# PEER value phase: two untransported tail blocks, spread-out weighing and sort, one accumulation stream with the fallback inside it, and retuned block limits

A Trainium2 kernel in Tile, reviewed for correctness before it was run.

## The reference

~~~python
import jax, jax.numpy as jnp
from jax import lax
import numpy as np
D_MODEL = 2048
BATCH = 1
SEQ = 256
DEPTH = 1
CHUNK = 64
Q_BLOCK = 128
D_CONV = D_MODEL // 2
CONV_GROUPS = 8
CONV_K = 3
QK_NOPE = 128
QK_ROPE = 64
V_HEAD = 128
MLA_HEADS = (D_MODEL // 2) // V_HEAD
D_ATTN_OUT = MLA_HEADS * V_HEAD
Q_LORA = D_MODEL // 4
KV_LORA = D_MODEL // 4
ROPE_THETA = 10000.0
D_MIX = D_CONV + D_ATTN_OUT
IN_SPLIT_SIZES = (D_CONV, D_CONV, D_CONV, Q_LORA, KV_LORA, QK_ROPE)
IN_COLS = sum(IN_SPLIT_SIZES)
PEER_HEADS = 8
PEER_N_KEYS = 128
PEER_N_EXPERTS = PEER_N_KEYS * PEER_N_KEYS
PEER_QDIM = 256
PEER_TOPK = 16
PEER_TOKEN_BLOCK = 128
N_MOD = 6
EPS = 1e-6
NEG_INF = -1e30
kernel_name = 'hybrid_conv_mla_peer_adaln_block'
def rms_norm(x, g):
    x32 = x.astype(jnp.float32)
    y = x32 * lax.rsqrt(jnp.mean(x32 * x32, axis=-1, keepdims=True) + EPS)
    return (y * g.astype(jnp.float32)).astype(x.dtype)
def group_rms_norm(x, g, n_groups):
    shp = x.shape
    xg = x.reshape(shp[:-1] + (n_groups, shp[-1] // n_groups)).astype(jnp.float32)
    y = xg * lax.rsqrt(jnp.mean(xg * xg, axis=-1, keepdims=True) + EPS)
    return (y.reshape(shp) * g.astype(jnp.float32)).astype(x.dtype)
def rope_tables(seq, dim):
    inv = 1.0 / (ROPE_THETA ** (jnp.arange(0, dim, 2, dtype=jnp.float32) / dim))
    ang = jnp.arange(seq, dtype=jnp.float32)[:, None] * inv[None, :]
    return jnp.cos(ang), jnp.sin(ang)
def apply_rope(x, cos, sin):
    x32 = x.astype(jnp.float32)
    x1, x2 = jnp.split(x32, 2, axis=-1)
    out = jnp.concatenate([x1 * cos - x2 * sin, x2 * cos + x1 * sin], axis=-1)
    return out.astype(x.dtype)
def short_conv_mixer(b_gate, c_gate, h, conv_w):
    z = c_gate * h
    seq = z.shape[1]
    zp = jnp.pad(z, ((0, 0), (CONV_K - 1, 0), (0, 0)))
    y = conv_w[0] * zp[:, 0:seq]
    for k in range(1, CONV_K):
        y = y + conv_w[k] * zp[:, k:k + seq]
    return b_gate * y
def mla_attention(q_lat, kv_lat, k_rope_raw, g_q_lat, w_uq, g_kv_lat, w_ukv):
    bsz, seq, _ = q_lat.shape
    q = (rms_norm(q_lat, g_q_lat) @ w_uq).reshape(bsz, seq, MLA_HEADS, QK_NOPE + QK_ROPE)
    q_nope, q_rope = q[..., :QK_NOPE], q[..., QK_NOPE:]
    kv = (rms_norm(kv_lat, g_kv_lat) @ w_ukv).reshape(bsz, seq, MLA_HEADS, QK_NOPE + V_HEAD)
    k_nope, v = kv[..., :QK_NOPE], kv[..., QK_NOPE:]
    cos, sin = rope_tables(seq, QK_ROPE)
    q_rope = apply_rope(q_rope, cos[None, :, None, :], sin[None, :, None, :])
    k_rope = apply_rope(k_rope_raw, cos[None], sin[None])
    scale = (QK_NOPE + QK_ROPE) ** -0.5
    chunk_id = jnp.arange(seq) // CHUNK
    outs = []
    for blk in range(seq // Q_BLOCK):
        q0, q1 = blk * Q_BLOCK, (blk + 1) * Q_BLOCK
        s = (jnp.einsum('bqhd,bkhd->bhqk', q_nope[:, q0:q1], k_nope[:, :q1])
             + jnp.einsum('bqhr,bkr->bhqk', q_rope[:, q0:q1], k_rope[:, :q1])).astype(jnp.float32) * scale
        mask = chunk_id[None, :q1] <= chunk_id[q0:q1, None]
        s = jnp.where(mask, s, NEG_INF)
        p = jax.nn.softmax(s, axis=-1).astype(v.dtype)
        outs.append(jnp.einsum('bhqk,bkhd->bqhd', p, v[:, :q1]))
    o = jnp.concatenate(outs, axis=1)
    return o.reshape(bsz, seq, D_ATTN_OUT)
def peer_ffn(h, w_q, sub_keys, u_tab, v_tab):
    bsz, seq, d = h.shape
    q = (h @ w_q).reshape(bsz, seq, PEER_HEADS, 2, PEER_QDIM // 2)
    scores = jnp.einsum('bshpd,hpnd->bshpn', q, sub_keys).astype(jnp.float32)
    top_v, top_i = lax.top_k(scores, PEER_TOPK)
    cand = top_v[..., 0, :, None] + top_v[..., 1, None, :]
    cand = cand.reshape(bsz, seq, PEER_HEADS, PEER_TOPK * PEER_TOPK)
    best_v, best_i = lax.top_k(cand, PEER_TOPK)
    i1 = jnp.take_along_axis(top_i[..., 0, :], best_i // PEER_TOPK, axis=-1)
    i2 = jnp.take_along_axis(top_i[..., 1, :], best_i % PEER_TOPK, axis=-1)
    expert = i1 * PEER_N_KEYS + i2
    gate = jax.nn.softmax(best_v, axis=-1).astype(h.dtype)
    n_sel = PEER_HEADS * PEER_TOPK
    n_blk = (bsz * seq) // PEER_TOKEN_BLOCK
    hb = h.reshape(n_blk, PEER_TOKEN_BLOCK, d)
    eb = expert.reshape(n_blk, PEER_TOKEN_BLOCK, n_sel)
    gb = gate.reshape(n_blk, PEER_TOKEN_BLOCK, n_sel)
    def token_block(args):
        hx, ids, g = args
        u = u_tab[ids]
        a = jnp.einsum('td,tnd->tn', hx, u)
        act = jax.nn.gelu(a, approximate=False) * g
        return jnp.einsum('tn,tnd->td', act, v_tab[ids])
    out = lax.map(token_block, (hb, eb, gb))
    return out.reshape(bsz, seq, d)
def setup_inputs(seed: int = 0) -> dict:
    key = jax.random.key(seed)
    ks = jax.random.split(key, 20)
    f32 = jnp.float32
    nrm = lambda k, shape, s: jax.random.normal(k, shape, f32) * s
    gain = lambda k, shape: 1.0 + 0.02 * jax.random.normal(k, shape, f32)
    L = DEPTH
    return {
        'x': jax.random.normal(ks[0], (BATCH, SEQ, D_MODEL), f32),
        'c': jax.random.normal(ks[1], (BATCH, D_MODEL), f32),
        'w_ada': nrm(ks[2], (L, D_MODEL, N_MOD * D_MODEL), 0.5 * D_MODEL ** -0.5),
        'b_ada': nrm(ks[3], (L, N_MOD * D_MODEL), 0.02),
        'g_norm_mix': gain(ks[4], (L, D_MODEL)),
        'w_in': nrm(ks[5], (L, D_MODEL, IN_COLS), D_MODEL ** -0.5),
        'conv_w': nrm(ks[6], (L, CONV_K, D_CONV), CONV_K ** -0.5),
        'g_q_lat': gain(ks[7], (L, Q_LORA)),
        'w_uq': nrm(ks[8], (L, Q_LORA, MLA_HEADS * (QK_NOPE + QK_ROPE)), Q_LORA ** -0.5),
        'g_kv_lat': gain(ks[9], (L, KV_LORA)),
        'w_ukv': nrm(ks[10], (L, KV_LORA, MLA_HEADS * (QK_NOPE + V_HEAD)), KV_LORA ** -0.5),
        'g_out_conv': gain(ks[11], (L, D_CONV)),
        'g_out_attn': gain(ks[12], (L, D_ATTN_OUT)),
        'w_out': nrm(ks[13], (L, D_MIX, D_MODEL), D_MIX ** -0.5),
        'g_norm_ffn': gain(ks[14], (L, D_MODEL)),
        'peer_w_q': nrm(ks[15], (L, D_MODEL, PEER_HEADS * PEER_QDIM), D_MODEL ** -0.5),
        'peer_sub_keys': nrm(ks[16], (L, PEER_HEADS, 2, PEER_N_KEYS, PEER_QDIM // 2), (PEER_QDIM // 2) ** -0.5),
        'peer_u': nrm(ks[17], (L, PEER_N_EXPERTS, D_MODEL), D_MODEL ** -0.5),
        'peer_v': nrm(ks[18], (L, PEER_N_EXPERTS, D_MODEL), PEER_HEADS ** -0.5),
        'g_final': gain(ks[19], (D_MODEL,)),
    }
def reference(x, c, w_ada, b_ada, g_norm_mix, w_in, conv_w, g_q_lat, w_uq, g_kv_lat, w_ukv,
              g_out_conv, g_out_attn, w_out, g_norm_ffn, peer_w_q, peer_sub_keys, peer_u, peer_v, g_final):
    split_at = np.cumsum(IN_SPLIT_SIZES)[:-1].tolist()
    c_act = jax.nn.silu(c)
    for l in range(DEPTH):
        mod = c_act @ w_ada[l] + b_ada[l]
        sh_m, sc_m, gt_m, sh_f, sc_f, gt_f = [m[:, None, :] for m in jnp.split(mod, N_MOD, axis=-1)]
        h = rms_norm(x, g_norm_mix[l]) * (1 + sc_m) + sh_m
        proj = h @ w_in[l]
        b_g, c_g, h_c, q_lat, kv_lat, k_rope_raw = jnp.split(proj, split_at, axis=-1)
        conv_out = short_conv_mixer(b_g, c_g, h_c, conv_w[l])
        attn_out = mla_attention(q_lat, kv_lat, k_rope_raw, g_q_lat[l], w_uq[l],
                                 g_kv_lat[l], w_ukv[l])
        merged = jnp.concatenate([group_rms_norm(conv_out, g_out_conv[l], CONV_GROUPS),
                                  group_rms_norm(attn_out, g_out_attn[l], MLA_HEADS)], axis=-1)
        x = x + gt_m * (merged @ w_out[l])
        h2 = rms_norm(x, g_norm_ffn[l]) * (1 + sc_f) + sh_f
        x = x + gt_f * peer_ffn(h2, peer_w_q[l], peer_sub_keys[l], peer_u[l], peer_v[l])
    return rms_norm(x, g_final)
_drawn_inputs = setup_inputs
def setup_inputs(seed=0):
    import zlib
    import numpy as np
    out = dict(_drawn_inputs(seed))
    spreads = {}
    factors = {'g_norm_mix': 6.227,
     'g_q_lat': 8.0,
     'g_kv_lat': 8.0,
     'g_out_conv': 53.746,
     'g_out_attn': 21.419,
     'g_norm_ffn': 24.758,
     'g_final': 24.733}
    for name, (base, spread) in spreads.items():
        noise = np.random.default_rng([zlib.crc32(name.encode()), seed]).standard_normal(out[name].shape)
        drawn = base * np.exp(spread * noise) if base else spread * noise
        out[name] = __import__('jax').numpy.asarray(drawn.astype(out[name].dtype))
    for name, factor in factors.items():
        out[name] = (out[name] * factor).astype(out[name].dtype)
    return out
~~~

## The kernel before

This version passed the check below.

Parts that the change does not touch are left out, as marked.

~~~python
from contextlib import ExitStack
import numpy as np
import concourse.bass as bass
import concourse.tile as tile
from concourse import mybir
from concourse._compat import with_exitstack
F32 = mybir.dt.float32
F32R = mybir.dt.float32r
BF = mybir.dt.bfloat16
U32 = mybir.dt.uint32
I32 = mybir.dt.int32
AF = mybir.ActivationFunctionType
ALU = mybir.AluOpType
AX = mybir.AxisListType
PSUM = bass.MemoryType.PSUM
DRAM = bass.MemoryType.DRAM
D = 2048
T = 256
NC_ = D // 128
EPS = 1e-6
NEG = -1e30
HEADS = 8
PHEADS = 8
TOPK = 16
NBLK = 128
UPART = 64
WRAW = 3
ARBUFS = 0
S2BUFS = 7
SIDE = 3.3
HPP = 60
HPU = 100
HPV = 0
T0_TO = 81
T1_FROM = 28
T1_TO = 111
SORT_SIDE = 3.0
ADA_STEPS = (3, 3, 2)
ADA_LAST = (0, 1, 1)
PACE = (48 - sum(ADA_LAST)) / 43.0
ADA_PE = (2, 3, 6, 7, 10, 13)
ABLK = 8
TB = 16
VEC = {}
_off = 0
for _n, _w in (("c", 16), ("b_ada", 80), ("g_norm_mix", 16), ("g_norm_ffn", 16), ("conv_w", 24),
               ("g_q_lat", 4), ("g_kv_lat", 4), ("g_out_conv", 8), ("g_out_attn", 8)):
    VEC[_n] = _off
    _off += _w
NVEC = _off
class Halves:
    def __init__(self, parts):
        self.parts = parts
    def __getitem__(self, key):
        return self.parts[key[1] // 8][:, key[1] % 8]
def AGENDA(attend, conv_norm):
    return {
        3: [lambda: attend(0, 0)],
        5: [lambda: attend(1, 0)],
        7: [lambda: attend(1, 2)],
        9: [lambda: attend(0, 4)],
        11: [lambda: attend(1, 4)],
        13: [lambda: attend(1, 6)],
        15: [lambda: conv_norm(0, 4, "cn0")],
        17: [lambda: conv_norm(4, 2, "cn1")],
    }
@with_exitstack
def hybrid_block_kernel(
    ctx: ExitStack,
    tc: tile.TileContext,
    xT: bass.AP,
    vecs: bass.AP,
    w_ada: bass.AP,
    w_ada01: bass.AP,
    w_in: bass.AP,
    w_in0: bass.AP,
    w_uq: bass.AP,
    w_ukv: bass.AP,
    w_out: bass.AP,
    w_q: bass.AP,
    keys: bass.AP,
    peer_u: bass.AP,
    peer_v: bass.AP,
    b_gtf: bass.AP,
    g_final: bass.AP,
    c_rope: bass.AP,
    c_mask: bass.AP,
    c_mats: bass.AP,
    out: bass.AP,
):
    nc = tc.nc
    V, S, PE = nc.vector, nc.scalar, nc.tensor
    cst = ctx.enter_context(tc.tile_pool(name="cst", bufs=1))
    wp = ctx.enter_context(tc.tile_pool(name="wp", bufs=2))
    psp = ctx.enter_context(tc.tile_pool(name="psp", bufs=8, space=PSUM))
    drp = ctx.enter_context(tc.tile_pool(name="drp", bufs=1, space=DRAM))
    gd = drp.tile([T // TB, 128, 128, TB], F32, name="gd")
    xd = drp.tile([2, 128, 2048], F32, name="xd")
    actd = drp.tile([NBLK * 128, T], F32, name="actd")
    def ps_tile(name):
        return psp.tile([128, 512], F32, tag="ps", name=name)
    ident = cst.tile([128, 128], F32, name="ident")
    ones = cst.tile([128, 128], F32, name="ones")
    V.memset(ones, 1.0)
    iota = cst.tile([128, 128], F32, name="iota")
    nc.gpsimd.iota(iota, pattern=[[1, 128]], base=0, channel_multiplier=0,
                   allow_small_or_imprecise_dtypes=True)
    pidx = cst.tile([128, 1], F32, name="pidx")
    nc.gpsimd.iota(pidx, pattern=[[0, 1]], base=0, channel_multiplier=1,
                   allow_small_or_imprecise_dtypes=True)
    modc = cst.tile([128, 5, 16], F32, name="modc")
    cact = cst.tile([128, 16], F32, name="cact")
    def load_raw(src, name):
        raw = wp.tile([128, 2048], F32, tag="wraw", name=name, bufs=WRAW)
        nc.sync.dma_start(raw, src)
        return raw
    def load_split(src, name, hp=HPP, alloc=None):
        raw = load_raw(src, "r" + name)
        with tc.high_priority(offset=hp):
            if alloc is not None:
                hi, lo = alloc("h" + name), alloc("l" + name)
            else:
                hi = wp.tile([128, 2048], F32R, tag="whi", name="h" + name)
                lo = wp.tile([128, 2048], F32R, tag="wlo", name="l" + name)
            S.activation(hi, raw, AF.Copy)
            V.tensor_tensor(lo, raw, hi.bitcast(F32), ALU.subtract)
        return hi, lo
    def split_to(src, hi, lo):
        S.activation(hi, src, AF.Copy)
        V.tensor_tensor(lo, src, hi.bitcast(F32), ALU.subtract)
    def mm3(dst, w, rhs, ncx, woff=0, sets=None):
        whi, wlo = w
        rhi, rlo = rhs
        sets = sets or (tuple(range(ncx)),)
        for cs in sets:
            for c in cs:
                sl = slice((woff + c) * 128, (woff + c + 1) * 128)
                PE.matmul(dst, lhsT=whi[:, sl], rhs=rhi[:, c], start=(c == sets[0][0]), stop=False)
                PE.matmul(dst, lhsT=whi[:, sl], rhs=rlo[:, c], start=False, stop=False)
            for c in cs:
                sl = slice((woff + c) * 128, (woff + c + 1) * 128)
                PE.matmul(dst, lhsT=wlo[:, sl], rhs=rhi[:, c], start=False, stop=(c == sets[-1][-1]))
    def rstd_of(pool, tag, ss, n, shape, name, bufs):
        def mk(k):
            return pool.tile(shape, F32, tag=tag, name=f"{name}{k}", bufs=bufs)
# ... lines 146 to 152 left out
        V.scalar_tensor_tensor(r, v, 1.5, r, ALU.add, ALU.mult)
        return r
    def ada_acc(acc, m, k, pool=None):
        if pool is None:
            raw = load_raw(w_ada[m - 2, k], f"ada{m}_{k}")
        else:
            raw = pool.tile([128, 2048], F32, tag="ar", name=f"ada{m}_{k}", bufs=ARBUFS)
            nc.sync.dma_start(raw, w_ada[m - 2, k])
        if k == 0:
            V.tensor_scalar(acc, raw, cact[:, 0:1], None, ALU.mult)
        else:
            V.scalar_tensor_tensor(acc, raw, cact[:, k:k + 1], acc, ALU.mult, ALU.add)
    with tc.tile_pool(name="pre", bufs=1) as pre:
        def s2(name):
            return pre.tile([128, 512], F32, tag="s2", name=name, bufs=S2BUFS)
        def t8(name, dt=F32, shape=(128, 8, 256)):
            return pre.tile(list(shape), dt, tag="t8", name=name, bufs=6)
        vec = pre.tile([128, NVEC], F32, name="vec")
        nc.sync.dma_start(vec, vecs)
        nc.sync.dma_start(ident, c_mats[:, 0])
        perm = pre.tile([128, 128], F32, name="perm")
        zsel = pre.tile([128, 31], F32, name="zsel")
        V.memset(zsel, 0.0)
        V.memset(zsel[:, 15:16], 1.0)
        def vcol(name, i):
            o = VEC[name] + i
            return vec[:, o:o + 1]
        xt = pre.tile([128, 16, 256], F32, name="xt")
        for i in range(2):
            nc.sync.dma_start(xt[:, 8 * i:8 * i + 8], xT[:, 8 * i:8 * i + 8])
        rope_t = pre.tile([128, 2, 256], F32, name="rope_t")
        mask_t = pre.tile([128, 2, 512], F32, name="mask_t")
# ... lines 185 to 190 left out
        def spawn(gen):
            pending.append(gen)
            step(gen)
        def step(gen):
            if next(gen, StopIteration) is StopIteration:
                pending.remove(gen)
        def tick():
            for gen in list(pending):
                step(gen)
        def drain():
            while pending:
                tick()
        def ada_finish(m, acc):
            p = ps_tile(f"adaps{m}")
            for j in range(16):
                PE.matmul(p[:16, :128], lhsT=zsel[:, 15 - j:31 - j], rhs=acc[:, j * 128:(j + 1) * 128],
# ... lines 207 to 212 left out
        def ada_cols(m, c0, src):
# ... lines 214 to 217 left out
            if m in (1, 4):
                g = VEC["g_norm_mix" if m == 1 else "g_norm_ffn"] + c0
                V.scalar_tensor_tensor(dst, dst, 1.0, vec[:, g:g + n], ALU.add, ALU.mult)
        def ada_stream(ms):
            for m in ms:
                acc = t8(f"acc{m}", shape=(128, 2048))
                for k in range(16):
                    ada_acc(acc, m, k, pre if ARBUFS else None)
                    if k == 15:
                        spawn(ada_finish(m, acc))
                    yield
        def small(name, n):
            return pre.tile([128, n], F32, tag="sm", name=name, bufs=6)
# ... lines 231 to 234 left out
        def rstd_cols(ps, k, n, nm):
# ... lines 236 to 242 left out
            V.scalar_tensor_tensor(r, v, 1.5, r, ALU.add, ALU.mult)
            return r
        def rstd_bc(r, cols, nm):
            pb = ps_tile(nm)
            for i, c in enumerate(cols):
                PE.matmul(pb[:, i * 128:(i + 1) * 128], lhsT=r[:, c:c + 1].to_broadcast([128, 128]),
                          rhs=ident, start=True, stop=True)
            return pb
        def big(tag, name, dt=F32R, shape=(128, 16, 256)):
            return cst.tile(list(shape), dt, tag=tag, name=name)
        def shift_split(src, shift, hi, lo):
            S.activation(hi, src, AF.Identity, bias=shift)
            V.scalar_tensor_tensor(lo, src, shift, hi.bitcast(F32), ALU.add, ALU.subtract)
        sacc = s2("sacc")
        for c in range(16):
            sq = s2(f"xsq{c}")
            S.activation(sq[:, :256], xt[:, c], AF.Square)
            if c == 0:
                V.tensor_copy(sacc[:, :256], sq[:, :256])
            else:
                V.tensor_tensor(sacc[:, :256], sacc[:, :256], sq[:, :256], ALU.add)
        pss = ps_tile("xss")
        ss_cols(pss, sacc, 0)
        rb0 = rstd_bc(rstd_cols(pss, 2, D, "n0"), (0, 1), "n0b")
        r0 = pre.tile([128, 256], F32, name="r0")
# ... lines 268 to 270 left out
        def feed(x):
            tick()
            pace[0] += x
            while pace[0] >= 1.0:
                pace[0] -= 1.0
                next(ada, None)
        h = big("T1", "hhi"), big("T2", "hlo")
        NG0 = w_in0.shape[0]
        pin = [ps_tile(f"pin{i}") for i in range(2 * NG0)]
        xsv = {}
        def ada_q(q):
            for m in (1, 0):
                acc = s2(f"acc{m}_{q}")
                prow = ps_tile(f"adarow{m}_{q}")
                for kg in range(4):
                    raw = t8(f"ada{m}_{q}_{kg}", shape=(128, 4, 512))
# ... lines 287 to 320 left out
        krT = pre.tile([128, 256], F32, name="krT")
        kr2 = pre.tile([128, 2, 256], F32, name="kr2")
        V.memset(kr2, 0.0)
        qrT = pre.tile([128, 4, 256], F32, name="qrT")
        ym = big("T3a", "ym", F32, (128, 8, 256))
        def lat_chain(which, gname):
# ... lines 327 to 346 left out
            split_to(lat[:, sl], lathi[:, sl], latlo[:, sl])
        def rope(dst, raw, nm, after=None):
            yield
            sw = ps_tile(nm + "sw")
# ... lines 351 to 447 left out
        ATT_SCALE = float(192 ** -0.5)
        def attend(qt, h0):
            nk = qt + 1
            kv = 128 * nk
            G = 4 // nk
# ... lines 453 to 463 left out
            st = pre.tile([128, 3, 4], F32, tag="st", name=nm + "st", bufs=3)
# ... lines 465 to 525 left out
        for q in range(4):
# ... lines 527 to 555 left out
            if q == 0:
                nc.sync.dma_start(perm, c_mats[:, 1])
                nc.sync.dma_start(rope_t, c_rope)
                nc.sync.dma_start(mask_t, c_mask)
        conv_group(0, [pin_nt(9 + i) for i in range(3)])
        conv_group(1)
# ... lines 562 to 564 left out
        vt = pre.tile([128, 2, 1024], F32, tag="t8", name="vt", bufs=6)
# ... lines 566 to 580 left out
        def wout_evict(dt, p):
# ... lines 582 to 584 left out
            if dt == 0:
                V.tensor_copy(sacc1[:, :256], sq[:, :256])
            else:
                V.tensor_tensor(sacc1[:, :256], sacc1[:, :256], sq[:, :256], ALU.add)
        def wout_scale(dt):
            S.activation(xs1[:, dt], xt[:, dt], AF.Copy, scale=modc[:, 4, dt:dt + 1])
        ws = [load_split(w_out[dt], f"wout{dt}") for dt in range(2)]
        pw = [ps_tile(f"pwout{dt}") for dt in range(2)]
        for k in range(2):
            for c in sets[k]:
                sl = slice(c * 128, (c + 1) * 128)
                for dt in range(2):
                    for i in range(2):
                        PE.matmul(pw[dt][:, :256], lhsT=ws[dt][0][:, sl], rhs=mgs[c // 8][i][:, c % 8],
                                  start=(k == 0 and c == sets[0][0] and i == 0), stop=False)
            if k == 0:
                tick()
            for dt in range(2):
                for c in sets[k]:
                    PE.matmul(pw[dt][:, :256], lhsT=ws[dt][1][:, c * 128:(c + 1) * 128], rhs=mgs[c // 8][0][:, c % 8],
                              start=False, stop=(k == 1 and c == sets[1][-1]))
            if k == 0:
                drain()
# ... lines 608 to 617 left out
        for _ in ada:
            pass
        drain()
        h2 = big("T1", "h2hi"), Halves([big(t, "h2lo" + t, F32R, (128, 8, 256)) for t in ("T3a", "T3b")])
        pss1 = ps_tile("x1ss")
        ss_cols(pss1, sacc1, 0)
        rb1 = rstd_bc(rstd_cols(pss1, 2, D, "n1"), (0, 1), "n1b")
# ... lines 625 to 629 left out
        for tt in range(2):
            x1 = t8(f"x1_{tt}", shape=(128, 2048))
            for d4 in range(4):
                p = ps_tile(f"x1p{tt}_{d4}")
                for j in range(4):
                    PE.transpose(p[:, j * 128:(j + 1) * 128],
                                 xt[:, 4 * d4 + j, tt * 128:(tt + 1) * 128], ident)
                S.activation(x1[:, d4 * 512:(d4 + 1) * 512], p, AF.Copy)
            S.dma_start(xd[tt], x1)
    ap_ = ctx.enter_context(tc.tile_pool(name="ap", bufs=1))
    gp = ctx.enter_context(tc.tile_pool(name="gp", bufs=2))
    sp = ctx.enter_context(tc.tile_pool(name="sp", bufs=1))
    def a8(name, shape=(128, 8, 256), dt=F32):
        return ap_.tile(list(shape), dt, tag="A", name=name, bufs=UPART // ABLK)
    def g8(name, shape, dt=F32):
        return gp.tile(list(shape), dt, tag="G", name=name)
    keyT = a8("keyT", (128, 16, 128))
    S.dma_start(keyT, keys)
    qT = [a8(f"qT{i}") for i in range(2)]
    sc = [a8(f"sc{i}", (128, 16, 128)) for i in range(2)]
    tks = a8("tks", (128, 2048))
    svs = [tks[:, i * 256:(i + 1) * 256].rearrange("p (h k) -> p h k", k=16) for i in range(2)]
    sis = [tks[:, 512 + i * 256:768 + i * 256].bitcast(U32).rearrange("p (h k) -> p h k", k=16)
           for i in range(2)]
    sifs = [tks[:, 1024 + i * 256:1280 + i * 256].rearrange("p (h k) -> p h k", k=16) for i in range(2)]
    def m1(name, dt=F32):
        return sp.tile([128, 256], dt, tag="m1", name=name, bufs=5)
    def e2(name):
        return sp.tile([128, 512], F32, tag="e2", name=name, bufs=4)
# ... lines 659 to 664 left out
    def key_scores(q4):
        for tt in range(2):
            ps = ps_tile(f"psc{q4}_{tt}")
            for j in range(4):
                hp = 4 * q4 + j
# ... lines 670 to 673 left out
    def key_topk(q4):
        for tt in range(2):
            for hp in range(4 * q4, 4 * q4 + 4):
                top16(svs[tt][:, hp], sis[tt][:, hp], sc[tt][:, hp], e2(f"tmp{tt}_{hp}")[:, :128])
    for nt in range(16):
        w = load_split(w_q[nt], f"wq{nt}")
        p = ps_tile(f"pq{nt}")
        mm3(p[:, :256], w, h2, 16)
        S.activation(qT[nt // 8][:, nt % 8], p[:, :256], AF.Copy)
        if nt % 4 == 0 and nt:
            key_scores(nt // 4 - 1)
        if nt % 4 == 1 and nt > 1:
            key_topk(nt // 4 - 1)
    i1T, i2T, gT = [m1(n) for n in ("i1T", "i2T", "gT")]
    work = cst.tile([128, 4096], F32, tag="T2", name="work")
    gmax = [work[:, 2048 + 128 * i:2176 + 128 * i] for i in range(2)]
    stages = {}
    def oh_make(tt, q):
        ohs = []
        for j in range(2):
            oh = e2(f"oh{tt}_{q}_{j}").rearrange("p (j a i) -> p j a i", j=2, a=2)
            for jj in range(2):
                t = tt * 128 + q * 4 + 2 * j + jj
                V.tensor_scalar(oh[:, jj, 0], iota, i2T[:, t:t + 1], None, ALU.is_equal)
                V.tensor_scalar(oh[:, jj, 1], iota, i1T[:, t:t + 1], gT[:, t:t + 1],
                                ALU.is_equal, ALU.mult)
            ohs.append(oh)
        return ohs
    def oh_use(tt, q, ohs):
        tb, qq = divmod(q, TB // 4)
        if qq == 0:
            stages[tt, tb] = g8(f"stage{tt}_{tb}", (128, 128, TB))
        stage = stages[tt, tb]
        p = ps_tile(f"gps{tt}_{q}")
        for j in range(4):
            oh = ohs[j // 2]
# ... lines 710 to 713 left out
        if qq == TB // 4 - 1:
            S.dma_start(gd[tt * (128 // TB) + tb], stage)
            if tb == 0:
                V.tensor_reduce(gmax[tt], stage, AX.X, ALU.max)
            else:
                mx = e2(f"mx{tt}_{tb}")[:, :128]
                V.tensor_reduce(mx, stage, AX.X, ALU.max)
                V.tensor_tensor(gmax[tt], gmax[tt], mx, ALU.max)
    def side_steps():
        key_scores(3)
        yield 0.5
        key_topk(3)
        yield 8.0
        held = None
        for tt in range(2):
            V.tensor_copy(sifs[tt], sis[tt])
            tk = sp.tile([128, 2048], F32, tag="tk", name=f"tk{tt}")
            cand = g8(f"cand{tt}", (128, 8, 16, 16))
            svv = svs[tt].rearrange("p (h two) k -> p h two k", two=2)
            sfv = sifs[tt].rearrange("p (h two) k -> p h two k", two=2)
            V.tensor_tensor(cand, svv[:, :, 0].unsqueeze(3).to_broadcast([128, 8, 16, 16]),
                            svv[:, :, 1].unsqueeze(2).to_broadcast([128, 8, 16, 16]), ALU.add)
            yield 2.7
            bv = tk[:, 768:896].rearrange("p (h k) -> p h k", k=16)
            bi = tk[:, 896:1024].bitcast(U32).rearrange("p (h k) -> p h k", k=16)
            for hh in range(8):
                top16(bv[:, hh], bi[:, hh], cand[:, hh].rearrange("p a b -> p (a b)"),
                      e2(f"tmc{tt}_{hh}")[:, :256])
                yield 1.7
            bs = tk[:, 1024:1152].bitcast(U32).rearrange("p (h k) -> p h k", k=16)
            sel = tk[:, 1152:1536].rearrange("p (s h k) -> p s h k", s=3, k=16)
            for which in range(2):
                if which == 0:
                    V.tensor_single_scalar(bs, bi, 4, ALU.logical_shift_right)
                else:
                    V.tensor_single_scalar(bs, bi, 15, ALU.bitwise_and)
                bf = tk[:, 1536:1664].rearrange("p (h k) -> p h k", k=16)
                V.tensor_copy(bf, bs)
                eq = g8(f"eq{tt}_{which}", (128, 8, 16, 16))
                V.tensor_tensor(eq, bf.unsqueeze(3).to_broadcast([128, 8, 16, 16]),
                                iota[:, :16].unsqueeze(1).unsqueeze(1).to_broadcast([128, 8, 16, 16]),
# ... lines 755 to 759 left out
                yield 4.4
            gs = tk[:, 1664:1680].rearrange("p (a h) -> p a h", a=2)
            V.tensor_tensor(sel[:, 2], bv, bv[:, :, 0:1].to_broadcast([128, 8, 16]), ALU.subtract)
            S.activation(sel[:, 2], sel[:, 2], AF.Exp)
# ... lines 764 to 766 left out
            yield 3.0
            pt = ps_tile(f"selT{tt}")
            for i in range(3):
                PE.transpose(pt[:, i * 128:(i + 1) * 128], sel[:, i].rearrange("p h k -> p (h k)"), ident)
            ts_ = slice(tt * 128, (tt + 1) * 128)
            V.tensor_copy(i1T[:, ts_], pt[:, 0:128])
            V.tensor_copy(i2T[:, ts_], pt[:, 128:256])
            V.tensor_copy(gT[:, ts_], pt[:, 256:384])
            yield 1.0
            for q in range(32):
                ohs = oh_make(tt, q)
                if held is not None:
                    oh_use(*held)
                held = (tt, q, ohs)
                yield 1.8
        oh_use(*held)
        yield 0.1
    def gtf_steps(acc):
        for k in range(16):
            ada_acc(acc, 5, k)
            yield
    def gtf_finish(acc):
        bt = g8("bt", (128, 2048))
        nc.gpsimd.dma_start(bt, b_gtf.partition_broadcast(128))
        for j in range(4):
            p = ps_tile(f"gtfp{j}")
            sl = slice(j * 512, (j + 1) * 512)
            PE.matmul(p, lhsT=ones, rhs=acc[:, sl], start=True, stop=True)
            V.tensor_tensor(acc[:, sl], p, bt[:, sl], ALU.add)
    perm = cst.tile([128, 128], U32, name="perm_idx")
    miss = cst.tile([128, 1], I32, name="miss")
    def sort_steps():
        tri = work[:, 0:128]
        V.tensor_scalar(tri, iota, pidx, None, ALU.is_gt)
        cls = work[:, 128:640].rearrange("p (c i) -> p c i", c=4)
        for tt in range(2):
            V.tensor_single_scalar(gmax[tt], gmax[tt], 0.0, ALU.is_gt)
        V.tensor_tensor(cls[:, 1], gmax[0], gmax[1], ALU.mult)
        V.tensor_tensor(cls[:, 0], gmax[0], cls[:, 1], ALU.subtract)
        V.tensor_tensor(cls[:, 2], gmax[1], cls[:, 1], ALU.subtract)
        V.tensor_tensor(cls[:, 3], gmax[0], cls[:, 2], ALU.add)
        V.tensor_scalar(cls[:, 3], cls[:, 3], -1.0, 1.0, ALU.mult, ALU.add)
        yield 1.5
        pt = ps_tile("clstot")
        for c in range(4):
            PE.matmul(pt[:, c:c + 1], lhsT=cls[:, c], rhs=ones[:, 0:1], start=True, stop=True)
        tot = work[:, 1408:1416]
        V.tensor_copy(tot[:, 0:4], pt[:, 0:4])
        PE.matmul(pt[:, 8:12], lhsT=ones, rhs=tot[:, 0:4], start=True, stop=True)
        V.tensor_copy(tot[:, 4:8], pt[:, 8:12])
        yield 1.5
        pr = ps_tile("rank")
        PE.matmul(pr, lhsT=tri, rhs=cls.rearrange("p c i -> p (c i)"), start=True, stop=False,
                  skip_group_check=True)
        for c in range(4):
            for k in range(c + 1):
                PE.matmul(pr[:, c * 128:(c + 1) * 128], lhsT=tot[:, k:k + 1].to_broadcast([128, 128]),
                          rhs=tri if k == c else ones, start=False, stop=(c == 3 and k == 3),
                          skip_group_check=True)
        rk = e2("rk")
        V.tensor_tensor(rk, cls.rearrange("p c i -> p (c i)"), pr, ALU.mult)
        rank = work[:, 640:1024].rearrange("p (c i) -> p c i", c=3)
        V.tensor_reduce(rank[:, 0], rk.rearrange("p (c i) -> p i c", c=4), AX.X, ALU.add)
        ri = rank[:, 1].bitcast(U32)
        rj = rank[:, 2].bitcast(U32)
        V.tensor_copy(ri, rank[:, 0])
        V.tensor_single_scalar(rj, ri, 7, ALU.logical_shift_right)
        V.tensor_single_scalar(ri, ri, 127, ALU.bitwise_and)
        plo = work[:, 1024:1280].rearrange("p (c i) -> p c i", c=2)
        V.tensor_copy(plo[:, 0], ri)
        V.tensor_copy(plo[:, 1], rj)
        lim = work[:, 1416:1420]
        V.tensor_scalar(lim[:, 0:1], tot[:, 4:5], -1.0, 128.0 * T1_FROM, ALU.mult, ALU.add)
        V.tensor_tensor(lim[:, 1:2], tot[:, 4:5], tot[:, 5:6], ALU.add)
        V.tensor_tensor(lim[:, 2:3], lim[:, 1:2], tot[:, 6:7], ALU.add)
        V.tensor_single_scalar(lim[:, 1:2], lim[:, 1:2], -128.0 * T0_TO, ALU.add)
        V.tensor_single_scalar(lim[:, 2:3], lim[:, 2:3], -128.0 * T1_TO, ALU.add)
        V.tensor_reduce(lim[:, 3:4], lim[:, 0:3], AX.X, ALU.max)
        V.tensor_single_scalar(lim[:, 3:4], lim[:, 3:4], 0.0, ALU.is_gt)
        V.tensor_copy(miss, lim[:, 3:4])
        yield 4.0
        pi = ps_tile("inv")
        for ch in range(8):
            isl = slice(ch * 16, (ch + 1) * 16)
            oh = a8(f"sl{ch}", (128, 2, 16, 128), BF)
            vals = a8(f"sv{ch}", (128, 16, 2, 128), BF)
            it = iota.unsqueeze(1).to_broadcast([128, 16, 128])
            for i in range(2):
                V.tensor_tensor(oh[:, i], it, plo[:, i, isl].unsqueeze(2).to_broadcast([128, 16, 128]),
                                ALU.is_equal)
                yield 2.4
            V.tensor_scalar(vals[:, :, 0], oh[:, 1], pidx, None, ALU.mult)
            V.tensor_tensor(vals[:, :, 1], oh[:, 1], iota[:, isl].unsqueeze(2).to_broadcast([128, 16, 128]),
                            ALU.mult)
            yield 3.2
            for i in range(16):
                PE.matmul(pi[:, :256], lhsT=oh[:, 0, i], rhs=vals[:, i].rearrange("p a b -> p (a b)"),
                          start=(ch == 0 and i == 0), stop=(ch == 7 and i == 15))
        pf = work[:, 1280:1408]
        V.tensor_copy(pf, pi[:, 0:128])
        V.scalar_tensor_tensor(pf, pi[:, 128:256], 128.0, pf, ALU.mult, ALU.add)
        V.tensor_copy(perm, pf)
        yield 1.0
    side = side_steps()
    budget = 0.0
    def pay(x):
        nonlocal budget
        budget += x
        while budget > 0:
            st = next(side, None)
            if st is None:
                break
            budget -= st
    ab = []
    def weigh(k):
        gg = g8(f"gg{k}", (128, T // TB, ABLK, TB))
        nc.gpsimd.dma_start(gg, gd[:, :, k * ABLK:(k + 1) * ABLK, :].rearrange("tb p i t -> p tb i t"))
        av = ab[k].rearrange("p i (a t) -> p i a t", t=TB)
        V.tensor_tensor(av, av, gg.rearrange("p a i t -> p i a t"), ALU.mult)
        nc.gpsimd.dma_start(actd[k * ABLK * 128:(k + 1) * ABLK * 128].rearrange("(i p) t -> p i t", p=128), ab[k])
    for i1 in range(NBLK):
        if i1 % ABLK == 0:
            ab.append(a8(f"A{i1}"))
        w = load_split(peer_u[i1], f"u{i1}", HPU)
        p = ps_tile(f"pu{i1}")
        mm3(p[:, :256], w, h2, 16)
        S.activation(ab[-1][:, i1 % ABLK], p[:, :256], AF.Gelu)
        if i1 < UPART:
            pay(SIDE)
        else:
            if i1 == UPART:
                for _ in side:
                    pass
                gtf = sp.tile([128, 2048], F32, tag="tk", name="gtf")
                gts = gtf_steps(gtf)
                side = sort_steps()
                budget = 0.0
                for k in range(UPART // ABLK):
                    weigh(k)
            if i1 % ABLK == ABLK - 1:
                weigh(i1 // ABLK)
            pay(SORT_SIDE)
            if i1 % 3 == 2:
                next(gts, None)
            if i1 == NBLK - 10:
                for _ in gts:
                    pass
                gtf_finish(gtf)
    for _ in side:
        pass
    v_rows = peer_v.rearrange("b p d -> (b p) d")
    def gather(b, tag=""):
        ix = bass.IndirectOffsetOnAxis(ap=perm[:, b:b + 1], axis=0)
        raw = wp.tile([128, 2048], F32, tag="wraw", name=f"rv{tag}{b}", bufs=WRAW)
        nc.gpsimd.indirect_dma_start(raw, None, v_rows, ix)
        av = m1(f"m{tag}{b}")
        nc.gpsimd.indirect_dma_start(av, None, actd[:, :], ix)
        return raw, av
    def split_v(b, raw, av, tts, tag=""):
        with tc.high_priority(offset=HPV):
            hi = wp.tile([128, 2048], F32R, tag="whi", name=f"hv{tag}{b}")
            lo = wp.tile([128, 2048], F32R, tag="wlo", name=f"lv{tag}{b}")
            S.activation(hi, raw, AF.Copy)
            V.tensor_tensor(lo, raw, hi.bitcast(F32), ALU.subtract)
        mh = m1(f"mh{tag}{b}", F32R)
        ml = m1(f"ml{tag}{b}", F32R)
        cs = slice(tts[0] * 128, (tts[-1] + 1) * 128)
        split_to(av[:, cs], mh[:, cs], ml[:, cs])
        return hi, lo, mh, ml
    def vmm(po, ops, tt, first, last):
        whi, wlo, mh, ml = ops
        tsl = slice(tt * 128, (tt + 1) * 128)
        for i, (lhs, rhs) in enumerate(((mh, whi), (mh, wlo), (ml, whi))):
            for d4 in range(4):
                PE.matmul(po[tt * 4 + d4], lhsT=lhs[:, tsl], rhs=rhs[:, d4 * 512:(d4 + 1) * 512],
                          start=(first and i == 0), stop=(last and i == 2))
    def passes(units, tag):
        po = [ps_tile(f"po{tag}{i}") for i in range(8)]
        seen = {tt: [b for b, tts in units if tt in tts] for tt in range(2)}
        for b, tts in units:
            raw, av = gather(b, tag)
            ops = split_v(b, raw, av, tts, tag)
            for tt in tts:
                vmm(po, ops, tt, b == seen[tt][0], b == seen[tt][-1])
            yield b, po
    oacc = cst.tile([128, 2, 2048], F32, tag="T2", name="oacc")
    for tt in range(2):
        nc.sync.dma_start(oacc[:, tt], xd[tt])
    rest = []
    main = []
    for b in range(NBLK):
        tts = [b < T0_TO, T1_FROM <= b < T1_TO]
        main.append((b, [tt for tt in range(2) if tts[tt]]))
        rest.append((b, [tt for tt in range(2) if not tts[tt]]))
    main = [u for u in main if u[1]]
    rest = [u for u in rest if u[1]]
    def add_up(po, j, tt, name):
        ds_ = slice(j * 512, (j + 1) * 512)
        tmp = e2(name)
        V.tensor_tensor(tmp, po[tt * 4 + j], gtf[:, ds_], ALU.mult)
        V.tensor_tensor(oacc[:, tt, ds_], oacc[:, tt, ds_], tmp, ALU.add)
    flag = nc.values_load(miss[0:1, 0:1], min_val=0, max_val=1)
    with tc.If(flag > 0):
        for _, po in passes(rest, "x"):
            pass
        for tt in range(2):
            for j in range(4):
                add_up(po, j, tt, f"evx{tt}_{j}")
    gfin = a8("gfin", (128, 2048))
    nc.sync.dma_start(gfin, g_final.partition_broadcast(128))
    for _, po in passes(main, ""):
        pass
    for tt in range(2):
        fs = sp.tile([128, 4], F32, tag="fs", name=f"fs{tt}", bufs=2)
        for d4 in range(4):
            add_up(po, d4, tt, f"ev{tt}_{d4}")
            sq = e2(f"fsq{tt}_{d4}")
            S.activation(sq, oacc[:, tt, d4 * 512:(d4 + 1) * 512], AF.Square, accum_out=fs[:, d4:d4 + 1])
        fsum = sp.tile([128, 1], F32, tag="fsum", name=f"fsum{tt}", bufs=2)
        V.tensor_reduce(fsum, fs, AX.X, ALU.add)
        r = rstd_of(sp, "frs", fsum, D, [128, 1], f"fr{tt}", 4)
        for d4 in range(4):
            ds_ = slice(d4 * 512, (d4 + 1) * 512)
            V.tensor_tensor(oacc[:, tt, ds_], oacc[:, tt, ds_], gfin[:, ds_], ALU.mult)
        for hf in range(2):
            hs = slice(hf * 1024, (hf + 1) * 1024)
            if hf:
                S.activation(oacc[:, tt, hs], oacc[:, tt, hs], AF.Copy, scale=r)
            else:
                V.tensor_scalar(oacc[:, tt, hs], oacc[:, tt, hs], r, None, ALU.mult)
            (S if hf else nc.sync).dma_start(out[tt * 128:(tt + 1) * 128, hs], oacc[:, tt, hs])
def _col(a):
    a = np.asarray(a).reshape(-1, 128)
    return np.ascontiguousarray(a.T)
def _lhs_tiles(w):
    k, n = w.shape
    return np.ascontiguousarray(w.reshape(k // 128, 128, n // 128, 128).transpose(2, 1, 0, 3)).reshape(
        n // 128, 128, k)
def _consts():
    f = np.float32
    inv = (f(1.0) / (f(10000.0) ** (np.arange(0, 64, 2, dtype=f) / f(64)))).astype(f)
    ang = (np.arange(T, dtype=f)[:, None] * inv[None, :]).astype(f)
    cos, sin = np.cos(ang).T, np.sin(ang).T
    rope = np.empty((128, 2, T), f)
    rope[:, 0] = np.tile(cos, (4, 1))
# ... lines 1012 to 1014 left out
    m0 = np.where((np.arange(128)[None] // 64) <= (q[:, None] // 64), f(0), f(NEG))
    m1 = np.where((np.arange(256)[None] // 64) <= ((q[:, None] + 128) // 64), f(0), f(NEG))
    mask[:, 0] = np.tile(m0, (1, 4))
    mask[:, 1] = np.tile(m1, (1, 2))
# ... lines 1019 to 1023 left out
    mats[:, 1] = pm
    return rope, mask, mats
def kernel(**inputs):
    import concourse.bacc as _bacc
# ... lines 1028 to 1057 left out
    pu = a["peer_u"][0].reshape(128, 128, 16, 128).transpose(0, 3, 2, 1).reshape(128, 128, 2048)
    pv = a["peer_v"][0].reshape(128, 128, 2048)
    rope, mask, mats = _consts()
    named = [("xT", xT), ("vecs", vecs), ("w_ada", w_ada), ("w_ada01", ada01), ("w_in", w_in), ("w_in0", w_in0), ("w_uq", uq), ("w_ukv", ukv),
             ("w_out", w_out), ("w_q", w_q), ("keys", keys), ("peer_u", pu), ("peer_v", pv),
             ("b_gtf", a["b_ada"][0][5 * D:]), ("g_final", a["g_final"]),
             ("c_rope", rope), ("c_mask", mask), ("c_mats", mats)]
    nc = _bacc.Bacc("TRN2", target_bir_lowering=False, num_devices=1)
    arrays, args = {}, []
    for name, arr in named:
        arr = np.ascontiguousarray(arr)
        arrays[f"in_{name}_dram"] = arr
        args.append(nc.dram_tensor(f"in_{name}_dram", arr.shape, _mybir.dt.from_np(arr.dtype),
                                   kind="ExternalInput").ap())
    args.append(nc.dram_tensor("out_0_dram", (T, D), _mybir.dt.from_np(np.dtype("float32")),
                               kind="ExternalOutput").ap())
    with _tile.TileContext(nc) as tc:
        hybrid_block_kernel(tc, *args)
    r = _run(nc, [arrays], core_ids=[0])
    return r.results[0]["out_0_dram"].reshape(1, T, D)
~~~

## The change

The change shortens the hand-over from the PEER activation loop to the value product. The last two expert blocks stay out of the sort and are multiplied straight from SBUF, so the index sort and the first value gathers can finish while those blocks are still computed. Weighing of the first 64 blocks is spread over later iterations and its stores move to the scalar queue. Value rows use the eight freed "A" slots, gathered activations and their splits are batched in larger tiles, and the rare fallback now adds into the same eight PSUM banks as the main stream.

~~~diff
--- before.py
+++ after.py
@@ -30,12 +30,16 @@
 SIDE = 3.3
 HPP = 60
 HPU = 100
 HPV = 0
-T0_TO = 81
+T0_TO = 80
 T1_FROM = 28
-T1_TO = 111
-SORT_SIDE = 3.0
+T1_TO = 109
+SORT_FROM = 82
+SORT_SIDE = 2.2
+TAIL = 2
+AHEAD = 4
+REST_AT = 14
 ADA_STEPS = (3, 3, 2)
 ADA_LAST = (0, 1, 1)
 PACE = (48 - sum(ADA_LAST)) / 43.0
 ADA_PE = (2, 3, 6, 7, 10, 13)
@@ -800,22 +804,23 @@
         V.tensor_scalar(tri, iota, pidx, None, ALU.is_gt)
         cls = work[:, 128:640].rearrange("p (c i) -> p c i", c=4)
         for tt in range(2):
             V.tensor_single_scalar(gmax[tt], gmax[tt], 0.0, ALU.is_gt)
+            V.memset(gmax[tt][:, NBLK - TAIL:], 0.0)
         V.tensor_tensor(cls[:, 1], gmax[0], gmax[1], ALU.mult)
         V.tensor_tensor(cls[:, 0], gmax[0], cls[:, 1], ALU.subtract)
         V.tensor_tensor(cls[:, 2], gmax[1], cls[:, 1], ALU.subtract)
         V.tensor_tensor(cls[:, 3], gmax[0], cls[:, 2], ALU.add)
         V.tensor_scalar(cls[:, 3], cls[:, 3], -1.0, 1.0, ALU.mult, ALU.add)
-        yield 1.5
+        yield 3.0
         pt = ps_tile("clstot")
         for c in range(4):
             PE.matmul(pt[:, c:c + 1], lhsT=cls[:, c], rhs=ones[:, 0:1], start=True, stop=True)
         tot = work[:, 1408:1416]
         V.tensor_copy(tot[:, 0:4], pt[:, 0:4])
         PE.matmul(pt[:, 8:12], lhsT=ones, rhs=tot[:, 0:4], start=True, stop=True)
         V.tensor_copy(tot[:, 4:8], pt[:, 8:12])
-        yield 1.5
+        yield 3.0
         pr = ps_tile("rank")
         PE.matmul(pr, lhsT=tri, rhs=cls.rearrange("p c i -> p (c i)"), start=True, stop=False,
                   skip_group_check=True)
         for c in range(4):
@@ -843,9 +848,9 @@
         V.tensor_single_scalar(lim[:, 2:3], lim[:, 2:3], -128.0 * T1_TO, ALU.add)
         V.tensor_reduce(lim[:, 3:4], lim[:, 0:3], AX.X, ALU.max)
         V.tensor_single_scalar(lim[:, 3:4], lim[:, 3:4], 0.0, ALU.is_gt)
         V.tensor_copy(miss, lim[:, 3:4])
-        yield 4.0
+        yield 5.0
         pi = ps_tile("inv")
         for ch in range(8):
             isl = slice(ch * 16, (ch + 1) * 16)
             oh = a8(f"sl{ch}", (128, 2, 16, 128), BF)
@@ -857,9 +862,9 @@
                 yield 2.4
             V.tensor_scalar(vals[:, :, 0], oh[:, 1], pidx, None, ALU.mult)
             V.tensor_tensor(vals[:, :, 1], oh[:, 1], iota[:, isl].unsqueeze(2).to_broadcast([128, 16, 128]),
                             ALU.mult)
-            yield 3.2
+            yield 4.4
             for i in range(16):
                 PE.matmul(pi[:, :256], lhsT=oh[:, 0, i], rhs=vals[:, i].rearrange("p a b -> p (a b)"),
                           start=(ch == 0 and i == 0), stop=(ch == 7 and i == 15))
         pf = work[:, 1280:1408]
@@ -877,14 +882,23 @@
             if st is None:
                 break
             budget -= st
     ab = []
-    def weigh(k):
+    held = list(range(UPART // ABLK))
+    def weigh(k, n=ABLK):
         gg = g8(f"gg{k}", (128, T // TB, ABLK, TB))
         nc.gpsimd.dma_start(gg, gd[:, :, k * ABLK:(k + 1) * ABLK, :].rearrange("tb p i t -> p tb i t"))
         av = ab[k].rearrange("p i (a t) -> p i a t", t=TB)
-        V.tensor_tensor(av, av, gg.rearrange("p a i t -> p i a t"), ALU.mult)
-        nc.gpsimd.dma_start(actd[k * ABLK * 128:(k + 1) * ABLK * 128].rearrange("(i p) t -> p i t", p=128), ab[k])
+        gv = gg.rearrange("p a i t -> p i a t")
+        V.tensor_tensor(av[:, :n], av[:, :n], gv[:, :n], ALU.mult)
+        put(k, n)
+        return av, gv
+    def put(k, n):
+        S.dma_start(actd[k * ABLK * 128:(k * ABLK + n) * 128].rearrange("(i p) t -> p i t", p=128), ab[k][:, :n])
+    zero = e2("zero")
+    V.memset(zero, 0.0)
+    S.dma_start(actd[(NBLK - TAIL) * 128:].rearrange("(i p) t -> p i t", p=128),
+                zero.rearrange("p (i t) -> p i t", i=TAIL))
     for i1 in range(NBLK):
         if i1 % ABLK == 0:
             ab.append(a8(f"A{i1}"))
         w = load_split(peer_u[i1], f"u{i1}", HPU)
@@ -892,91 +906,119 @@
         mm3(p[:, :256], w, h2, 16)
         S.activation(ab[-1][:, i1 % ABLK], p[:, :256], AF.Gelu)
         if i1 < UPART:
             pay(SIDE)
-        else:
-            if i1 == UPART:
-                for _ in side:
-                    pass
-                gtf = sp.tile([128, 2048], F32, tag="tk", name="gtf")
-                gts = gtf_steps(gtf)
-                side = sort_steps()
-                budget = 0.0
-                for k in range(UPART // ABLK):
-                    weigh(k)
-            if i1 % ABLK == ABLK - 1:
-                weigh(i1 // ABLK)
+            continue
+        if i1 == UPART:
+            for _ in side:
+                pass
+            gtf = sp.tile([128, 2048], F32, tag="tk", name="gtf")
+            gts = gtf_steps(gtf)
+            side = sort_steps()
+            budget = 0.0
+        if i1 % 2 == 0 and held:
+            weigh(held.pop(0))
+        if i1 % ABLK == ABLK - 1 and i1 < NBLK - 1:
+            weigh(i1 // ABLK)
+        if i1 == NBLK - TAIL - 1:
+            last = weigh(i1 // ABLK, ABLK - TAIL)
+        if i1 >= NBLK - TAIL:
+            r = i1 % ABLK
+            V.tensor_tensor(last[0][:, r], last[0][:, r], last[1][:, r], ALU.mult)
+        if i1 >= SORT_FROM:
             pay(SORT_SIDE)
-            if i1 % 3 == 2:
-                next(gts, None)
-            if i1 == NBLK - 10:
-                for _ in gts:
-                    pass
-                gtf_finish(gtf)
+        if i1 % 3 == 2:
+            next(gts, None)
+        if i1 == NBLK - 10:
+            for _ in gts:
+                pass
+            gtf_finish(gtf)
     for _ in side:
         pass
     v_rows = peer_v.rearrange("b p d -> (b p) d")
-    def gather(b, tag=""):
-        ix = bass.IndirectOffsetOnAxis(ap=perm[:, b:b + 1], axis=0)
-        raw = wp.tile([128, 2048], F32, tag="wraw", name=f"rv{tag}{b}", bufs=WRAW)
-        nc.gpsimd.indirect_dma_start(raw, None, v_rows, ix)
-        av = m1(f"m{tag}{b}")
-        nc.gpsimd.indirect_dma_start(av, None, actd[:, :], ix)
-        return raw, av
-    def split_v(b, raw, av, tts, tag=""):
+    po = [ps_tile(f"po{i}") for i in range(8)]
+    def index(b):
+        return bass.IndirectOffsetOnAxis(ap=perm[:, b:b + 1], axis=0)
+    def v_raw(b, name):
+        raw = a8(f"rv{name}", (128, 2048))
+        if b >= 0:
+            nc.gpsimd.indirect_dma_start(raw, None, v_rows, index(b))
+        else:
+            nc.sync.dma_start(raw, peer_v[NBLK + b])
+        return raw
+    def v_block(raw, av, mm, tts, name, start=(), stop=()):
         with tc.high_priority(offset=HPV):
-            hi = wp.tile([128, 2048], F32R, tag="whi", name=f"hv{tag}{b}")
-            lo = wp.tile([128, 2048], F32R, tag="wlo", name=f"lv{tag}{b}")
+            hi = wp.tile([128, 2048], F32R, tag="whi", name=f"hv{name}")
+            lo = wp.tile([128, 2048], F32R, tag="wlo", name=f"lv{name}")
             S.activation(hi, raw, AF.Copy)
             V.tensor_tensor(lo, raw, hi.bitcast(F32), ALU.subtract)
-        mh = m1(f"mh{tag}{b}", F32R)
-        ml = m1(f"ml{tag}{b}", F32R)
+        mh, ml = mm
         cs = slice(tts[0] * 128, (tts[-1] + 1) * 128)
         split_to(av[:, cs], mh[:, cs], ml[:, cs])
-        return hi, lo, mh, ml
-    def vmm(po, ops, tt, first, last):
-        whi, wlo, mh, ml = ops
-        tsl = slice(tt * 128, (tt + 1) * 128)
-        for i, (lhs, rhs) in enumerate(((mh, whi), (mh, wlo), (ml, whi))):
-            for d4 in range(4):
-                PE.matmul(po[tt * 4 + d4], lhsT=lhs[:, tsl], rhs=rhs[:, d4 * 512:(d4 + 1) * 512],
-                          start=(first and i == 0), stop=(last and i == 2))
-    def passes(units, tag):
-        po = [ps_tile(f"po{tag}{i}") for i in range(8)]
-        seen = {tt: [b for b, tts in units if tt in tts] for tt in range(2)}
-        for b, tts in units:
-            raw, av = gather(b, tag)
-            ops = split_v(b, raw, av, tts, tag)
+        for tt in tts:
+            tsl = slice(tt * 128, (tt + 1) * 128)
+            for i, (lhs, rhs) in enumerate(((mh, hi), (mh, lo), (ml, hi))):
+                for d4 in range(4):
+                    PE.matmul(po[tt * 4 + d4], lhsT=lhs[:, tsl], rhs=rhs[:, d4 * 512:(d4 + 1) * 512],
+                              start=(tt in start and i == 0), stop=(tt in stop and i == 2))
+    def stream(units, tag, raws=()):
+        raws = list(raws)
+        final = {}
+        for n, (b, tts) in enumerate(units):
             for tt in tts:
-                vmm(po, ops, tt, b == seen[tt][0], b == seen[tt][-1])
-            yield b, po
+                final[tt] = n
+        for n, (b, tts) in enumerate(units):
+            if n % 8 == 0:
+                mc = g8(f"m{tag}{n}", (128, 8, 256))
+            if n % 4 == 0:
+                mm = wp.tile([128, 4, 2, 256], F32R, tag="wraw", name=f"mm{tag}{n}", bufs=WRAW)
+            if n >= len(raws):
+                raws.append(v_raw(b, f"{tag}{b}"))
+            nc.gpsimd.indirect_dma_start(mc[:, n % 8], None, actd[:, :], index(b))
+            v_block(raws[n], mc[:, n % 8], (mm[:, n % 4, 0], mm[:, n % 4, 1]), tts, f"{tag}{b}",
+                    stop=[tt for tt in tts if tag == "" and final[tt] == n])
+            yield n
+    units = []
+    rest = []
+    for b in range(NBLK):
+        tts = [b < T0_TO, T1_FROM <= b < T1_TO]
+        units.append((b, [tt for tt in range(2) if tts[tt]]))
+        rest.append((b, [tt for tt in range(2) if not tts[tt]]))
+    both = [u for u in units if len(u[1]) == 2]
+    ones_ = [u for u in units if len(u[1]) == 1]
+    rest = [u for u in rest if u[1]]
+    main = []
+    late = ones_[-4:]
+    ones_ = ones_[:-4]
+    while both or ones_:
+        if both:
+            main.append(both.pop(0))
+        if ones_:
+            main.append(ones_.pop(0))
+    main += late
     oacc = cst.tile([128, 2, 2048], F32, tag="T2", name="oacc")
     for tt in range(2):
         nc.sync.dma_start(oacc[:, tt], xd[tt])
-    rest = []
-    main = []
-    for b in range(NBLK):
-        tts = [b < T0_TO, T1_FROM <= b < T1_TO]
-        main.append((b, [tt for tt in range(2) if tts[tt]]))
-        rest.append((b, [tt for tt in range(2) if not tts[tt]]))
-    main = [u for u in main if u[1]]
-    rest = [u for u in rest if u[1]]
+    tails = [v_raw(i - TAIL, f"d{i}") for i in range(TAIL)]
+    raws = [v_raw(b, f"{b}") for b, _ in main[:AHEAD]]
+    for i in range(TAIL):
+        v_block(tails[i], ab[-1][:, ABLK - TAIL + i], [m1(f"m{x}d{i}", F32R) for x in "hl"], (0, 1), f"d{i}",
+                start=(0, 1) if i == 0 else ())
+    gfin = None
+    for n in stream(main, "", raws):
+        if n == REST_AT:
+            flag = nc.values_load(miss[0:1, 0:1], min_val=0, max_val=1)
+            with tc.If(flag > 0):
+                for _ in stream(rest, "x"):
+                    pass
+        if n == len(main) - 20:
+            gfin = a8("gfin", (128, 2048))
+            nc.sync.dma_start(gfin, g_final.partition_broadcast(128))
     def add_up(po, j, tt, name):
         ds_ = slice(j * 512, (j + 1) * 512)
         tmp = e2(name)
         V.tensor_tensor(tmp, po[tt * 4 + j], gtf[:, ds_], ALU.mult)
         V.tensor_tensor(oacc[:, tt, ds_], oacc[:, tt, ds_], tmp, ALU.add)
-    flag = nc.values_load(miss[0:1, 0:1], min_val=0, max_val=1)
-    with tc.If(flag > 0):
-        for _, po in passes(rest, "x"):
-            pass
-        for tt in range(2):
-            for j in range(4):
-                add_up(po, j, tt, f"evx{tt}_{j}")
-    gfin = a8("gfin", (128, 2048))
-    nc.sync.dma_start(gfin, g_final.partition_broadcast(128))
-    for _, po in passes(main, ""):
-        pass
     for tt in range(2):
         fs = sp.tile([128, 4], F32, tag="fs", name=f"fs{tt}", bufs=2)
         for d4 in range(4):
             add_up(po, d4, tt, f"ev{tt}_{d4}")
~~~

## The check

The check is the build for the chip, then a run in the instruction-level simulator with its race detector on. The run must end, and the outputs must be finite and agree with the reference within bounds. The ways it can end:

A. it passes
B. a data race: two accesses to the same memory (SBUF, PSUM or DRAM) that nothing orders, a PSUM bank conflict among them
C. a semaphore race: a wait that different increments can meet, or an increment or clear that is not ordered with a wait and can change what the wait sees
D. deadlock or hang: instructions wait on each other for ever, whether the build finds the cycle, the simulator stops, or the run times out
E. NaN or inf turns up in an output or on the way
F. wrong values: finite, but they differ from the reference by more than the check allows
G. a read of memory that was never written or still holds another tile's data, or an access out of bounds
H. the build refuses the kernel: no space, an operand or instruction that the hardware rules do not allow, or a check of the builder such as low-precision accumulation
I. the chip stops the program with an error

## The review, before the run

**Tail blocks.** `V.memset(gmax[tt][:, NBLK - TAIL:], 0.0)` comes after `is_gt` and before the class arithmetic. The 256 tail experts therefore become class 3 and are absent from the class 0 to 2 counts in `tot`. Sorted positions can still name them, so their `actd` rows must be finite and zero. The `zero` store covers rows 16128 to 16383. `put(15, 6)` covers 15360 to 16127, and `put` for k = 0..14 covers the rest. No row is unwritten and no two stores overlap. The direct product reads `ab[-1][:, 6 + i]` after the per-block multiply at i1 = 126 and 127, against `peer_v[126]` and `peer_v[127]`. Nothing is counted twice.

**Weigh schedule.** `held` pops k = 0..7 at i1 = 64, 66, ..., 78. k = 8..14 run at 71, 79, ..., 119, and k = 15 runs at 125. Each index occurs once.

**Slots of tag "A" (8).** The gelu into A64 comes before `weigh(0)` in the code while A0..A56 hold all eight slots. `weigh(0)` depends on nothing in A64, so it can be scheduled first, as in the old version. The new point is that `put` issues on the scalar queue. It also needs nothing from A64, so the scheduler can place it ahead of the blocked gelu.

A72 needs A8, which is freed by the weigh at 66. From i1 = 82 at most two A tiles plus a few `sl`/`sv` tiles are live. At the end A120, two tail rows and four prefetched rows make seven.

**Sort budget.** The yields sum to 3 + 3 + 5 + 8 × 9.2 + 1 = 85.6. Forty-six payments of 2.2 give 101.2, so the sort ends near i1 = 121. A drain loop follows anyway.

**Tag "G" (2).** gg8 is written before gg4, but its release needs only A64, whose slot comes from gg0. gg15 lives from 125 to 127, and m0 takes the other slot.

**PSUM.** The eight `po` tiles fill all banks, and no later `ps_tile` follows. `start=(0, 1)` on the first tail block opens each bank once. Every later matmul accumulates. `stop` falls at n = 102 for half 0 and n = 108 for half 1. Evacuation comes after the stream in code.

**Fallback.** `main` has 52 + 57 = 109 units. `rest` has 28 + 29 + 19 = 76 and is the exact complement per token half. Class limits are recomputed from the reduced counts in `tot`, so a miss still selects the fallback. It adds into the open banks with neither start nor stop, and `add_up` then applies `gtf` once.

**Tiles that straddle the `If`.** This place deserves the least trust. At `n == REST_AT` (14), unit 15 is still due, so m8 in "G" and mm12 in "wraw" stay live across the block. Inside, "G" has one free slot and "wraw" has two. Each `mx` tile dies before the next is needed, so one slot suffices. All `rv` tiles up to 14 are already consumed, leaving "A" free. Tiles after the block come later in tag order and cannot take those slots first. The old version already reused "wraw", "whi" and "wlo" before, inside and after its `If`.

**Other reuse.** `oacc` takes the slot of `work` only after `perm` and `miss` are copied out. The tail splits need four `m1` slots out of five, and the i1T, i2T and gT tiles are finished by then. `zero` is an `e2` tile freed by its own store. `gfin` is allocated at n = 89 and stays live, leaving seven slots for rows.

**Reads and dtypes.** Single-half units write and read the same half of `mm`. Both of its writers produce F32R. The gather reads `actd[:, :]` whole, so it is ordered after every store, including those on the scalar queue. New tiles use existing tags at the same sizes, so SBUF does not grow.

**Numerics.** The three-term split is unchanged, and accumulation stays in FP32 PSUM.

Chances: A 0.78, B 0.04, C 0.02, D 0.06, E 0.01, F 0.03, G 0.02, H 0.03, I 0.01.

Forecast: A

## The result

The version deadlocked.

~~~text
DeadlockException: Deadlock detected!
Tile mmx0_15034 (needed by I-15032, BassTileConditionalBlock from kernel.py::1010) is waiting for a slot of tag 'wraw' of pool 'wp' (bufs=3); only 1 of that tag's slots is held (by mm12_14918), but this control-flow block can't start until as many are free as its body uses.
If the tiles on a line above must be live at the same time, raise bufs= for their tag or give some of them another tag.
  line 1116, in kernel: with _tile.TileContext(nc) as tc:
~~~

## The repair

A later version passed the same check. Against the failing version:

~~~diff
--- before.py
+++ after.py
@@ -32,19 +32,19 @@
 HPU = 100
 HPV = 0
 T0_TO = 80
 T1_FROM = 28
 T1_TO = 109
 SORT_FROM = 82
 SORT_SIDE = 2.2
 TAIL = 2
 AHEAD = 4
-REST_AT = 14
+REST_AT = 15
 ADA_STEPS = (3, 3, 2)
 ADA_LAST = (0, 1, 1)
 PACE = (48 - sum(ADA_LAST)) / 43.0
 ADA_PE = (2, 3, 6, 7, 10, 13)
 ABLK = 8
 TB = 16
 VEC = {}
 _off = 0
 for _n, _w in (("c", 16), ("b_ada", 80), ("g_norm_mix", 16), ("g_norm_ffn", 16), ("conv_w", 24),
~~~

## Why

The cause is where the fallback `If` stands in the main stream, set by `REST_AT = 14`, together with split tiles that span four units.

In `stream`, `if n % 4 == 0: mm = wp.tile([128, 4, 2, 256], F32R, tag="wraw", ...)` makes one tile for four units. `mm12` therefore serves units 12, 13, 14 and 15. The consumer loop stops at `if n == REST_AT:`, after the yield of unit 14, and places the `If` there. Unit 15 has not been issued, so `mm12` still has that unit's two `split_to` writes and its matmul reads to come.

In code order the events are these:

1. Unit 12 first writes `mm12`, which takes a slot of "wraw". Units 13 and 14 use it.
2. The conditional block follows. Its body runs `stream(rest, "x")`.
3. Unit 15 follows the block. Its `split_to` writes `mm12[:, 3]` and its matmuls read it. `mm12` can be released only after that.

The body asks for "wraw" too. `rest` has 28 + 29 + 19 = 76 units, hence 19 `mmx` tiles over `bufs=WRAW`, which is 3. A body with 19 tiles of a three-slot tag uses all three slots. The tool states the rule: the block "can't start until as many are free as its body uses". `mm12` holds one, so two are free and three are wanted.

The holder came first in the code, but its release lies behind the waiter. Unit 15 of `main` is block 7 on token half 0, and its matmuls add into `po[0]` to `po[3]`. The body adds into the same tiles, because blocks 80 to 127 are missing on half 0. Dependency tracking keeps unit 15's matmuls behind the block. The block waits for the slot of `mm12`, `mm12` waits for unit 15, and unit 15 waits for the block. The message names exactly this pair: `mmx0_15034`, wanted by the conditional block, and `mm12_14918`, holding.

The version before had no such tile. `passes(rest, "x")` stood wholly inside the `If`, `passes(main, "")` came after it, and the `raw`, `m`, `mh` and `ml` tiles each served one unit.

The repair's only line sets `REST_AT = 15`. The `If` now follows unit 15, the last user of `mm12`. `mm16` is made at n = 16, after the block. No "wraw" tile spans the block, so all three slots can come free before it. This cures the cycle rather than hiding it: the waiter no longer stands in front of its holder's release. The fallback still only adds into the open banks, one unit later, so what is summed does not change.

The value 15 also ends a group of eight. `if n % 8 == 0: mc = g8(...)` makes `m8` serve units 8 to 15, and "G" has two slots, while the body makes ten `mx` tiles. At 14, `m8` spanned the block as well. By the stated rule "G" would be one slot short too, but the message names only "wraw", so no run shows that. It follows that 11, which ends a group of four only, would probably fail on "G" (not run). Raising `WRAW` alone would not obviously help, because 19 tiles would use the added slot too (not run).

## On a chip

No program reaches a chip, because the build stops at the slot cycle; this rests on the tool message. Nothing shown says how a chip would behave if the body were limited to the two free slots.

## The review in hindsight

The review came to the right place and called it the one that "deserves the least trust". It found `mm12` and `m8` live across the block and counted the free slots correctly.

The step that went wrong is: "Each `mx` tile dies before the next is needed, so one slot suffices." The same was taken to hold for "wraw" with two free. This assumed that the body could rotate through whatever slots happened to be free, as straight-line code does. A conditional block is scheduled as one discrete unit, so the count to compare was free slots against the slots the body uses. That is three of three for 19 `mmx` tiles against `bufs=WRAW`. The exact rule appears only in the tool message, but the discrete unit was reason enough to doubt the rotation.

The support drawn from the old version, that it "already reused" the tags "before, inside and after its `If`", did not carry over. There no tile of those tags was used on both sides of the block.

The review saw that unit 15 was still due on `mm12`, but it did not ask whether that unit could run before the block. Unit 15's matmuls into `po`, which the body writes as well, would have closed the cycle on paper.

## What to carry to other kernels

When a conditional block is moved into the middle of a pipelined loop, list every tile that is first written before it and last used after it. For each such tag whose spanning tiles the body does not itself use, compare the slots left free with all the slots the body uses, not with the fewest it could manage on. Where one tile serves several trips, place the block where those groups end, and check every group size at once: here fours and eights, which trip 15 ends and trip 14 does not.
